# A change to a kernel

A Trainium2 kernel in Tile. Each change is traced through the code before it is run; then its result is given, and at the end why.

## The inputs

From the reference program:

~~~python
D_MODEL = 1024
BATCH = 1
SEQ = 512
DEPTH = 2
BLOCK = 128
NORM_EPS = 1e-6
SWA_WINDOW = 128
SWA_HEADS = 4
SWA_KV_HEADS = 2
SWA_HEAD_DIM = 64
CONV_WIDTH = 256
CONV_K = 3
MLA_HEADS = 4
MLA_Q_RANK = 256
MLA_KV_RANK = 128
MLA_NOPE_DIM = 64
MLA_ROPE_DIM = 32
MLA_V_DIM = 64
ROPE_THETA = 10000.0
SB_HEADS = 4
SB_HEAD_DIM = 64
GROUP_WIDTH = 256
N_GROUPS = 4
D_MIX = GROUP_WIDTH * N_GROUPS
A_Q = SWA_HEADS * SWA_HEAD_DIM
A_KV = SWA_KV_HEADS * SWA_HEAD_DIM
SB_W = SB_HEADS * SB_HEAD_DIM
IN_SIZES = (A_Q, A_KV, A_KV,
            CONV_WIDTH, CONV_WIDTH, CONV_WIDTH,
            MLA_Q_RANK, MLA_KV_RANK, MLA_ROPE_DIM,
            SB_W, SB_W, SB_W,
            D_MIX)
D_IN = int(sum(IN_SIZES))
SPLIT_IDX = [int(v) for v in np.cumsum(IN_SIZES)[:-1]]
GRID_W = 64
CTX_LEN = 256
HEAD_DIM = 64
ATTN_W = D_MODEL // 2
N_Q_HEADS = ATTN_W // HEAD_DIM
N_KV_HEADS = max(1, N_Q_HEADS // 4)
GQA_GROUP = N_Q_HEADS // N_KV_HEADS
KV_W = N_KV_HEADS * HEAD_DIM
Q0 = 0
def setup_inputs(seed=0):
    out = dict(first_inputs(seed))
    for name, value in second_inputs(seed + 1).items():
        if name != "x":
            out[name + "_2"] = value
    return out
def setup_inputs(seed=0):
    import zlib
    import numpy as np
    out = dict(_drawn_inputs(seed))
    spreads = {}
    factors = {'attn_sinks': 5.289,
     'conv_b': 8.0,
     'mla_q_norm': 5.051,
     'mla_kv_norm': 3.468,
     'ctx_2': 3.787,
     'g_pre_mix_2': 4.657,
     'g_post_mix_2': 4.634,
     'g_pre_ffn_2': 3.259,
     'g_post_ffn_2': 4.749,
     'g_q_2': 8.0,
     'g_k_2': 8.0,
     'b_hy_conv_2': 8.0,
     'hy_b1_2': 8.0,
     'hy_fr1_2': 8.0,
     'hy_b2_2': 7.226,
     'hy_fr2_2': 8.0,
     'b_ffn_conv_2': 8.0}
    for name, (base, spread) in spreads.items():
        noise = np.random.default_rng([zlib.crc32(name.encode()), seed]).standard_normal(out[name].shape)
        drawn = base * np.exp(spread * noise) if base else spread * noise
        out[name] = jnp.asarray(drawn.astype(out[name].dtype))
    for name, factor in factors.items():
        out[name] = (out[name] * factor).astype(out[name].dtype)
    return out
~~~

## The kernel

This version passes the check below. Parts that the changes do not touch are left out, as marked.

~~~python
import math
import numpy as np
import concourse.bass as bass
import concourse.tile as tile
from concourse import mybir
F32 = mybir.dt.float32
F32R = mybir.dt.float32r
I32 = mybir.dt.int32
AF = mybir.ActivationFunctionType
ALU = mybir.AluOpType
AX = mybir.AxisListType
PSUM = bass.MemoryType.PSUM
P = 128
D = 1024
KD = D // P
S = 512
NT = S // P
C = 256
DEPTH = 2
EPS = 1e-6
NEG = -1e30
THETA = 10000.0
TWO_PI = 2.0 * math.pi
A_Q, A_K, A_V = 0, 256, 384
B_B, B_C, B_X = 512, 768, 1024
C_Q, C_KV, C_KR = 1280, 1536, 1664
D_Q, D_K, D_V = 1696, 1952, 2208
GATE = 2464
def _r(a, n):
    return list(range(a, a + n))
# ... lines 31 to 37 left out
def tiles_a(w, cols):
    k = w.shape[0] // P
    out = w[:, np.concatenate([np.asarray(c) for c in cols])]
    out = out.reshape(k, P, len(cols), P).transpose(2, 1, 0, 3)
    return np.ascontiguousarray(out.reshape(len(cols), P, k * P))
def tiles_b(w, per):
    k, n = w.shape[0] // P, w.shape[1]
    out = w.reshape(k // per, per, P, n).transpose(0, 2, 1, 3)
    return np.ascontiguousarray(out.reshape(k // per, P, per * n))
def cols128(v):
    return np.ascontiguousarray(v.reshape(-1, P).T)
def constants():
    f = np.float32
    ident = np.eye(P, dtype=f)
# ... lines 52 to 69 left out
HEADS = 8
N_FF = 22
Q2, K2, V2, F2, H2 = 0, 512, 640, 768, 1024
HY_ORDER = (2, 4, 3, 5, 0, 1)
MIX_ROWS = np.concatenate(
    [np.concatenate([np.arange(64) + 64 * j, np.arange(64) + 64 * (4 + j)]) for j in range(4)] + [np.arange(512, 1024)]
)
def dft_tables():
# ... lines 78 to 80 left out
        nt = n // P
# ... lines 82 to 106 left out
        dec = np.exp(-tt[:, None] * deltas[None, :]).astype(f)
        bwd = dec.copy()
        bwd[0] = 0.0
        dec = np.concatenate([dec, bwd], axis=1)[order].reshape(nt, P, 512).transpose(1, 0, 2)
# ... lines 111 to 117 left out
    col = np.tile(np.arange(64, dtype=f), S // 64)
# ... lines 119 to 155 left out
    def taps(w, b, order):
        w = np.concatenate([w, b[None]], axis=0).reshape(4, -1, P)[:, order]
        return np.ascontiguousarray(w.transpose(2, 1, 0).reshape(P, -1))
    vec = []
# ... lines 160 to 211 left out
MARK = lambda label: None
def weave(*streams):
    live = [[g, float(total), 0.0] for g, total in streams]
    while live:
        s = min(live, key=lambda s: s[2] / s[1])
        try:
            s[2] += next(s[0])
        except StopIteration:
            live.remove(s)
def drain(gen):
    for _ in gen:
        pass
PAGES = [2048] * 23 + [720]
class Box:
    def __init__(self, **kw):
        self.__dict__.update(kw)
def shaped(ap, shape):
    if len(shape) == 1:
        return ap
    names = "abcd"[: len(shape)]
    return ap.rearrange(f"p ({' '.join(names)}) -> p {' '.join(names)}", **dict(zip(names, shape)))
class Arena:
    def __init__(self, pool, sizes, ends=None):
        self.pool, self.held, self.n, self.k, self.log = pool, {}, 0, 0, {}
        self.ends = ends
        if ends is None:
            self.any = {dt: pool.tile([P, max(sizes)], dt, tag=f"any{dt}", name=f"any_{j}") for j, dt in enumerate((F32, F32R))}
        else:
            self.pages = [Box(i=i, size=n, gaps=[(0, n)], tile=None, dt=None, since=0, ends={}) for i, n in enumerate(sizes)]
    def last(self):
        return [self.log.get(k, math.inf) for k in range(self.k)]
# ... lines 243 to 257 left out
    def new(self, *shape, dt=F32, k=None):
        self.n += 1
        if k is None:
            k, self.k = self.k, self.k + 1
        n = math.prod(shape)
        m = -(-n // 8) * 8
        if self.ends is None:
            ap = shaped(self.any[dt][:, :n], shape)
            self.held[id(ap)] = ap, k
            return ap
        end = self.ends[k]
        fit = self.pick(m, dt, end)
        if not fit:
            raise MemoryError(f"{m} {dt}: " + str([(p.i, str(p.dt), p.gaps) for p in self.pages]))
        p, (a, b) = fit
        if p.gaps == [(0, p.size)]:
            p.tile, p.dt = self.pool.tile([P, p.size], dt, tag=f"page{p.i}", name=f"page{p.i}_{self.n}"), dt
        at = b - m if m % 256 else a
        p.gaps.remove((a, b))
        p.gaps += [g for g in ((a, at), (at + m, b)) if g[0] < g[1]]
        p.ends[k, at] = end
        ap = shaped(p.tile[:, at : at + n], shape)
        self.held[id(ap)] = ap, k, p, at, m
        return ap
    def free(self, *aps):
        for ap in aps:
            if isinstance(ap, Ring):
                self.free(*ap.slots)
                continue
            if isinstance(ap, (list, tuple)):
                self.free(*ap)
                continue
            self.n += 1
            if self.ends is None:
                self.log[self.held[id(ap)][1]] = self.n
                continue
            _, k, p, at, m = self.held.pop(id(ap))
            del p.ends[k, at]
            gaps = []
            for a, b in sorted(p.gaps + [(at, at + m)]):
                if gaps and gaps[-1][1] == a:
                    gaps[-1] = (gaps[-1][0], b)
                else:
                    gaps.append((a, b))
            p.gaps, p.since = gaps, self.n
class Ring:
    def __init__(self, slots):
        self.slots, self.i = slots, -1
    def __call__(self, *shape):
        self.i += 1
        s = self.slots[self.i % len(self.slots)]
        return shaped(s[:, : math.prod(shape)], shape) if shape else s
class Net:
    def __init__(self, tc, ctx, dram, out, ends=None):
        self.ends = ends
        self.tc, self.nc, self.d, self.out = tc, tc.nc, dram, out
        self.n = 0
        self.const = ctx.enter_context(tc.tile_pool(name="const", bufs=1))
        self.dp = ctx.enter_context(tc.tile_pool(name="dram", bufs=1, space=bass.MemoryType.DRAM))
        ps = ctx.enter_context(tc.tile_pool(name="psum", bufs=1, space=PSUM))
        self.wides = [ps.tile([P, 2, 512], F32, tag=f"w{j}", name=f"w{j}") for j in range(2)]
        self.b = [w[:, j] for w in self.wides for j in range(2)]
        self.b += [ps.tile([P, 512], F32, tag=f"b{j}", name=f"b{j}") for j in range(4)]
        self.wf, self.kd, self.sd, self.L = {}, {}, {}, {}
        self.setup()
    def setup(self):
        nc, c = self.nc, self.const
        self.x = c.tile([P, NT, D], F32, tag="x", name="x")
        for t in range(2):
            nc.sync.dma_start(self.x[:, t, :], self.d["x"][t])
        self.ones = c.tile([P, P], F32, tag="ones", name="ones")
        nc.vector.memset(self.ones, 1.0)
        self.nhalf = c.tile([P, 16], F32, tag="nhalf", name="nhalf")
        nc.gpsimd.memset(self.nhalf, -0.5)
        self.ident = c.tile([P, P], F32, tag="ident", name="ident")
        sm = c.tile([P, 24 * 31], F32, tag="small", name="small")
        self.smalls, at = {}, 0
        for n in (1, 2, 4, 8, 16):
            self.smalls[n] = Ring([sm[:, at + n * j : at + n * j + n] for j in range(24)])
            at += 24 * n
        self.zb = c.tile([P, 512], mybir.dt.bfloat16, tag="zb", name="zb")
        nc.gpsimd.memset(self.zb, 0.0)
        self.pos = c.tile([P, NT], I32, tag="pos", name="pos")
        self.ar = Arena(c, PAGES, self.ends)
        self.new, self.free = self.ar.new, self.ar.free
        self.raw = self.ring(1024, 2)
        self.wh, self.wl = self.ring(1024, 2, F32R), self.ring(1024, 2, F32R)
        self.xn = self.ring(D, 2)
        self.wa, self.wd = self.ring(512, 4), self.ring(512, 3)
        self.lns, self.tanhs, self.sins = [], [], []
    def ring(self, n, count, dt=F32):
        return Ring([self.new(n, dt=dt) for _ in range(count)])
    def features(self, n):
        return [[self.new(n, dt=F32R) for _ in range(KD)] for _ in range(2)]
    def small(self, n):
        return self.smalls[n](n)
    def after(self, ins, earlier):
        for e in earlier:
            self.tc.add_manual_dep(
                ins.ins,
                e.ins.name,
                mybir.DependencyInfo(mybir.DependencyClass.NoSync, mybir.DependencyReason.DATA),
                reason="order",
            )
    def copy(self, out, in_):
        self.turn = getattr(self, "turn", 0) + 1
        if self.turn % 2:
            self.nc.scalar.activation(out, in_, AF.Copy)
        else:
            self.nc.vector.tensor_copy(out, in_)
    def split(self, src, h, l, scale=1.0):
        nc = self.nc
        if isinstance(scale, float) and scale == 1.0:
            nc.scalar.activation(h, src, AF.Copy)
            nc.vector.tensor_tensor(l, src, h.bitcast(F32), op=ALU.subtract)
        else:
            nc.scalar.activation(h, src, AF.Copy, scale=scale)
            nc.vector.scalar_tensor_tensor(l, src, scale, h.bitcast(F32), op0=ALU.mult, op1=ALU.subtract)
    def wload(self, src, n, keep=False):
        raw = self.raw(n)
        h, l = (self.new(n, dt=F32R), self.new(n, dt=F32R)) if keep else (self.wh(n), self.wl(n))
        self.nc.sync.dma_start(raw, src)
        self.split(raw, h, l)
        return h, l
    def room(self):
        new = self.new
        held, k = [], self.ar.k
        try:
            for _ in range(2):
                held.append(new(1024, dt=F32R))
            return Box(whole=held, halves=[[a[:, :512], a[:, 512:]] for a in held], held=held)
        except MemoryError:
            self.free(held)
            self.ar.k = k + 2
            halves = [[new(512, dt=F32R, k=k + j) for _ in range(2)] for j in range(2)]
            return Box(whole=None, halves=halves, held=halves)
    def fill(self, w, src):
        raw = self.raw()
        self.nc.sync.dma_start(raw, src)
        if w.whole:
            self.split(raw, *w.whole)
        else:
            for c in range(2):
                self.split(raw[:, 512 * c : 512 * c + 512], *(a[c] for a in w.halves))
    def mm3(self, out, lhsT, rhs, start, stop, skip=False):
        nc = self.nc
        (ah, al), (bh, bl) = lhsT, rhs
        first = nc.tensor.matmul(out, lhsT=ah, rhs=bh, start=start, stop=False, skip_group_check=skip)
        nc.tensor.matmul(out, lhsT=ah, rhs=bl, start=False, stop=False, skip_group_check=skip)
        nc.tensor.matmul(out, lhsT=al, rhs=bh, start=False, stop=stop, skip_group_check=skip)
        return first
    def rstd(self, ssq, n, dim):
        nc = self.nc
        r = self.small(n)
        nc.gpsimd.tensor_scalar(r, ssq, 1.0 / dim, EPS, op0=ALU.mult, op1=ALU.add)
        nc.gpsimd.tensor_tensor(r, r, self.nhalf[:, :n], op=ALU.pow)
        return r
    def square_sum(self, src, junk):
        s = self.small(1)
        self.nc.scalar.activation(junk, src, AF.Square, accum_out=s)
        return s
    def norm(self, xs, hT, at, scale, shift, banks):
        nc = self.nc
        ys = []
# ... lines 422 to 427 left out
        for f0 in range(0, KD, 2):
# ... lines 429 to 433 left out
            for j in range(2):
# ... lines 435 to 437 left out
                else:
# ... lines 439 to 445 left out
                    nc.vector.tensor_tensor(l[f], y, h[f].bitcast(F32), op=ALU.subtract)
    def project(self, src, order, yT, banks, ts, wo, steps):
        for n in steps:
            k = order[n]
            if n not in wo:
                wo[n] = self.wload(src[k], 1024, keep=True)
            for i, t in enumerate(ts):
                for c in range(2):
                    cs = slice(c * 512, c * 512 + 512)
                    a = tuple(y[k][:, t * P : t * P + P] for y in yT)
                    self.mm3(banks[2 * i + c], a, tuple(w[:, cs] for w in wo[n]), n == 0, n == KD - 1)
    def residual(self, banks, x, gain):
        nc = self.nc
        tmp = self.xn(D)
# ... lines 460 to 469 left out
        nc.vector.scalar_tensor_tensor(x, tmp, r, x, op0=ALU.mult, op1=ALU.add)
# ... lines 471 to 496 left out
        nc, new = self.nc, self.new
# ... lines 498 to 532 left out
    def block1(self):
        nc = self.nc
        b = self.b
        self.pa, self.py, self.pm, self.pt = Ring(b[:2]), Ring(b[2:4]), Ring(b[4:6]), Ring(b[6:])
        _, off = constants()
        first = {n: self.new(w) for n, (_, w) in off.items() if n != "ident"}
        fetch = lambda n, ap: nc.scalar.dma_start(ap, self.d["cst"][:, off[n][0] : off[n][0] + off[n][1]])
        fetch("ident", self.ident)
        self.causal, self.ntri, self.none, self.freqs = (first[n] for n in ("causal", "ntri", "none", "freqs"))
        self.swa_mask = (first["swa0"], first["swa"])
# ... lines 543 to 557 left out
            nc.scalar.dma_start(self.hyz[:33, c], self.d["hyz_" + tag])
        for n, ap in first.items():
            if n != "freqs":
                fetch(n, ap)
        prep = chain(self.filter_nets(), self.filters(0, "x", self.pm), self.filters(0, "c", self.pm), self.filters(1, "x", self.pm), self.fourier_weights(self.pm))
        for l in range(DEPTH):
            self.weave_hybrid(l, [(self.some(mod, 48), 48 * 0.45)] + ([(prep, 80.0)] if l == 0 else []))
            if l == DEPTH - 1:
                drain(mod)
                self.free(*first.values(), self.cos2, self.sin, self.nsin)
            nxt = Hybrid(self, 1) if l == 0 else self.second()
            self.finish_hybrid(l, nxt)
    def some(self, gen, n):
        for _, c in zip(range(n), gen):
            MARK("mod")
            yield c
    def weave_hybrid(self, l, side):
        self.ssq = self.small(16).rearrange("p (g t) -> p g t", g=4)
        self.gated = set()
        self.z, self.fin = {}, None
        weave((self.attention(l), 97.0), (self.dense(l), 108.0), *side)
        self.free(self.hT, self.fin, self.vec, self.sink, self.gc)
    def finish_hybrid(self, l, nxt):
        MARK(f"b1.{l} zT")
        zT = self.features(S)
        order = [2 * g + j for g in (3, 2, 0, 1) for j in range(2)]
        for f in order:
            self.split(self.z[f], zT[0][f], zT[1][f])
            self.free(self.z[f])
        self.leave(f"b1.{l}", self.d["b1_wo"][l], order, zT, self.gpost, nxt, 4 if l == 0 else 6)
    def mtile(self, l, u):
        w = self.wload(self.d["b1_wa"][l, u], 1024)
        ps = self.pm()
        for k in range(KD):
            ks = slice(k * P, k * P + P)
            self.mm3(ps, (w[0][:, ks], w[1][:, ks]), (self.hT[0][k], self.hT[1][k]), k == 0, k == KD - 1)
        return ps
    def dense(self, l):
        nc = self.nc
        self.sbqk = self.new(4, S)
        for j in range(4):
            MARK(f"b1.{l} d")
            ps = self.mtile(l, M1_DQ0 + j)
            nc.scalar.activation(self.sbqk[:, j, :], ps, AF.Copy, scale=0.125 if j % 2 == 0 else 1.0)
            yield 5.2
        self.gated.add("d")
        yield from self.gate_in(l, 3)
        self.swqk = self.new(3, S)
        for j in range(3):
            MARK(f"b1.{l} dense")
            ps = self.mtile(l, M1_AQ + j)
            nc.scalar.activation(self.swqk[:, j, :], ps, AF.Copy)
            yield 5.2
        self.gated.add("a")
        for g in (2, 0, 1):
            yield from self.gate_in(l, g)
        yield from self.conv(l)
    def gate_in(self, l, g):
        for j in range(2):
            MARK(f"b1.{l} dense")
            self.z[2 * g + j] = self.new(S)
            self.copy(self.z[2 * g + j], self.mtile(l, M1_G + 2 * g + j))
            yield 5.2
        self.gated.add(g)
    def attention(self, l):
        yield from self.mla_in(l)
        yield from self.wait("d")
        if l == 0:
            yield from self.wait("sins")
        yield from self.stick(l, self.sbqk)
        yield from self.mla_att(l)
        yield from self.wait("a")
        yield from self.swa(l, self.swqk)
    def wait(self, what):
        while what not in self.gated:
            yield 0.5
    def mla_in(self, l):
# ... lines 635 to 639 left out
        cT, kr = self.cT, self.kr
        krr, tmp = self.new(NT, 32), self.new(NT, 32)
        self.rope(krr, kr, tmp, self.cos2, self.sin, self.nsin)
        self.qT, self.kT, self.vc = self.new(4, S), self.new(4, S), self.new(NT, 4, 64)
        for t in range(NT):
# ... lines 645 to 674 left out
        self.free(wq, wkv, cT, kr, krr, tmp)
    def rope(self, out, x, tmp, cos, sin, nsin):
        nc = self.nc
        nc.vector.tensor_tensor(out, x, cos, op=ALU.mult)
        nc.vector.tensor_tensor(tmp[:, :, :16], x[:, :, 16:], nsin, op=ALU.mult)
        nc.vector.tensor_tensor(tmp[:, :, 16:], x[:, :, :16], sin, op=ALU.mult)
        nc.vector.tensor_tensor(out, out, tmp, op=ALU.add)
    def gate_act(self, g):
        nc = self.nc
        assert g in self.gated
        for j in range(2):
            zz = self.z[2 * g + j]
            t = self.fin()
            th = nc.scalar.activation(t, zz, AF.Tanh, scale=0.5)
            self.after(th, self.lns[-1:])
            self.tanhs.append(th)
            nc.vector.scalar_tensor_tensor(zz, t, 1.0, zz, op0=ALU.add, op1=ALU.mult)
    def pv_pair(self, y, va, vb, pa_, pb_, start, stop):
        nc = self.nc
        nc.tensor.matmul(y[:64], lhsT=va, rhs=pa_, start=start, stop=stop, tile_position=(0, 0), skip_group_check=True)
        nc.tensor.matmul(y[64:], lhsT=vb, rhs=pb_, start=start, stop=stop, tile_position=(0, 64), skip_group_check=True)
    def stick(self, l, qk):
        nc = self.nc
# ... lines 698 to 701 left out
        self.lns, self.tanhs = [], []
        ys = []
        sps = [self.ring(S - kt * P, 2) for kt in range(NT)]
        sa = self.ring(S, 2)
        for pr in range(2):
            y = self.py()
            nc.tensor.matmul(y, lhsT=self.zb[:, :P], rhs=self.zb, start=True, stop=False, skip_group_check=True)
            sp = {}
            att = {}
            for kt in range(NT - 1, -1, -1):
                MARK(f"b1.{l} stick")
                n = S - kt * P
                for hh in range(2):
                    rows = slice(64 * hh, 64 * hh + 64)
                    z = self.pa(n)
                    nc.tensor.matmul(z, lhsT=qk[rows, 2 * pr + 1, kt * P : kt * P + P], rhs=qk[rows, 2 * pr, kt * P :], start=True, stop=False, skip_group_check=True)
                    t = sps[kt]()
                    nc.scalar.activation(t, z, AF.Abs)
                    nc.scalar.activation(t, t, AF.Exp, scale=-1.0)
                    ln = nc.scalar.activation(t, t, AF.Ln, bias=1.0)
                    self.after(ln, [load])
                    self.lns.append(ln)
                    nc.vector.scalar_tensor_tensor(t, z, 0.0, t, op0=ALU.max, op1=ALU.add)
                    nc.gpsimd.affine_select(out=t[:, :P], in_=t[:, :P], pattern=[[1, P]], compare_op=ALU.is_gt, fill=0.0, base=0, channel_multiplier=-1)
                    sp[hh, kt] = t
                    nc.tensor.matmul(z, lhsT=self.ntri, rhs=t, start=False, stop=kt == NT - 1, skip_group_check=True)
                    for k2 in range(kt + 1, NT):
                        nc.tensor.matmul(z[:, (k2 - kt) * P :], lhsT=self.none, rhs=sp[hh, k2], start=False, stop=k2 == NT - 1, skip_group_check=True)
                    a = sa(n)
                    nc.scalar.activation(a, z, AF.Exp)
                    nc.gpsimd.affine_select(out=a[:, :P], in_=a[:, :P], pattern=[[1, P]], compare_op=ALU.is_gt, fill=0.0, base=0, channel_multiplier=-1)
                    att[hh] = a
                h0 = 2 * pr
                va, vb = (self.vad[:, kt, P + 64 * (h0 + j) : P + 64 * (h0 + j) + 64] for j in range(2))
                self.pv_pair(y[:, kt * P :], va, vb, att[0], att[1], False, kt == 0)
                yield 1.0 + 0.9 * (NT - kt)
            ys.append(y)
        self.free(*sps, sa, qk)
        yield from self.finish(l, 3, ys)
    def finish(self, l, g, ys):
        yield from self.wait(g)
        self.fin = self.fin or self.ring(512, 4)
        MARK(f"b1.{l} fin{g}")
        self.gate_act(g)
        for j in range(2):
            self.group_tile(g, j, ys[j])
        yield 2.5
        self.group_scale(g)
        yield 1.0
    def mla_att(self, l):
        nc = self.nc
        scale = 96.0**-0.5
        off = {0: 0, 1: 512, 3: 896, 2: 1024}
        ys = []
        prs = [self.new((i + 1) * P) for i in range(NT)]
        pTs = self.ring(1280, 2)
        for pr in range(2):
            pts = []
            for hh in range(2):
                MARK(f"b1.{l} mla")
                h = 2 * pr + hh
                pT = pTs()
                for i in range(NT):
                    n = (i + 1) * P
                    s = self.pa(n)
                    nc.tensor.matmul(s, lhsT=self.qT[:96, h, i * P : i * P + P], rhs=self.kT[:96, h, :n], start=True, stop=True)
                    self.softmax(prs[i], s, self.causal[:, 512 - n :], scale)
                for kts in ((0,), (1, 3), (2,)):
                    pt = self.pt()
                    at = 0
                    for kt in kts:
                        for i in range(kt, NT):
                            nc.tensor.transpose(pt[:, at : at + P], prs[i][:, kt * P : kt * P + P], self.ident)
                            at += P
                    o = off[kts[0]]
                    self.copy(pT[:, o : o + at], pt[:, :at])
                pts.append(pT)
                yield 3.5
                MARK(f"b1.{l} mla")
            y = self.py()
            for kt in range(NT):
                n = S - kt * P
                va, vb = (self.vc[:, kt, 2 * pr + j, :] for j in range(2))
                self.pv_pair(y[:, kt * P :], va, vb, *(p[:, off[kt] : off[kt] + n] for p in pts), kt == 0, kt == NT - 1)
            ys.append(y)
            yield 2.3
        self.free(self.qT, self.kT, self.vc, prs, pTs)
        yield from self.finish(l, 2, ys)
    def softmax(self, p, s, mask, scale):
        nc = self.nc
        m = self.small(1)
        nc.vector.tensor_tensor_reduce(p, s, mask, 1.0, -3e38, op0=ALU.add, op1=ALU.max, accum_out=m)
        nc.vector.tensor_scalar(m, m, -scale, None, op0=ALU.mult)
        z = self.small(1)
        nc.scalar.activation(p, p, AF.Exp, scale=scale, bias=m, accum_out=z)
        r = self.small(1)
        nc.vector.reciprocal(r, z)
        nc.vector.tensor_scalar(p, p, r, None, op0=ALU.mult)
    def swa(self, l, qk):
        nc = self.nc
        ys = [self.py() for _ in range(2)]
        swp = self.ring(1024, 2)
        for i in range(NT):
            MARK(f"b1.{l} swa")
# ... lines 806 to 810 left out
            for h in range(4):
                g, j = h // 2, h % 2
                rows = slice(64 * g, 64 * g + 64)
                s = self.pa(256)
                nc.tensor.matmul(s, lhsT=qk[rows, j, i * P : i * P + P], rhs=qk[rows, 2, w0 : w0 + 256], start=True, stop=True)
                nc.vector.tensor_tensor_reduce(p[:, h], s, mask, 1.0, -3e38, op0=ALU.add, op1=ALU.max, accum_out=m[:, h : h + 1])
            nm = self.small(4)
            nc.vector.scalar_tensor_tensor(nm, m, 0.125, self.sink, op0=ALU.mult, op1=ALU.max)
            es = self.small(4)
            nc.vector.tensor_tensor(es, self.sink, nm, op=ALU.subtract)
            nc.vector.tensor_scalar(nm, nm, -1.0, None, op0=ALU.mult)
            nc.scalar.activation(es, es, AF.Exp)
            for h in range(4):
                nc.scalar.activation(p[:, h], p[:, h], AF.Exp, scale=0.125, bias=nm[:, h : h + 1], accum_out=z[:, h : h + 1])
            nc.vector.tensor_tensor(z, z, es, op=ALU.add)
            nc.vector.reciprocal(z, z)
            for h in range(4):
                nc.vector.tensor_scalar(p[:, h], p[:, h], z[:, h : h + 1], None, op0=ALU.mult)
            nb = 1 if i == 0 else 2
            for b in range(nb):
                pt = self.pt()
                for h in range(4):
                    nc.tensor.transpose(pt[:, h * P : h * P + P], p[:, h, b * P : b * P + P], self.ident)
                pT = self.wa(4, P)
                self.copy(pT, pt.rearrange("p (h e) -> p h e", h=4))
                kt = max(0, i - 1) + b
                for g in range(2):
                    v = self.vad[:, kt, 64 * g : 64 * g + 64]
                    self.pv_pair(ys[g][:, i * P : i * P + P], v, v, pT[:, 2 * g], pT[:, 2 * g + 1], b == 0, b == nb - 1)
            yield 4.0
        self.free(swp, self.vad, qk)
        yield from self.finish(l, 0, ys)
    def conv(self, l):
        nc = self.nc
        ys = [self.new(S) for _ in range(2)]
        cv = self.ring(S + 8, 3)
        for j in range(2):
            MARK(f"b1.{l} conv")
            pc = self.mtile(l, M1_BC + j)
            c = cv(S)
            nc.scalar.activation(c, pc, AF.Copy)
            yield 5.2
            MARK(f"b1.{l} conv")
            px = self.mtile(l, M1_BX + j)
            u = cv(S + 2)
            nc.vector.memset(u[:, :2], 0.0)
            nc.vector.tensor_tensor(u[:, 2:], px, c, op=ALU.mult)
            y = ys[j]
            nc.vector.tensor_scalar(y, u[:, 2:], self.cw[:, 4 + j : 5 + j], self.cb[:, j : j + 1], op0=ALU.mult, op1=ALU.add)
            for k in range(2):
                nc.vector.scalar_tensor_tensor(y, u[:, k : k + S], self.cw[:, 2 * k + j : 2 * k + j + 1], y, op0=ALU.mult, op1=ALU.add)
            yield 5.2
            MARK(f"b1.{l} conv")
            pb = self.mtile(l, M1_BB + j)
            nc.vector.tensor_tensor(y, pb, y, op=ALU.mult)
            yield 5.2
        self.free(cv)
        yield from self.finish(l, 1, ys)
        self.free(ys)
    def group_tile(self, g, j, y):
        nc = self.nc
        f = 2 * g + j
        y2 = self.fin()
        nc.scalar.activation(y2, y, AF.Square)
        zz = self.z[f]
        nc.vector.scalar_tensor_tensor(zz, y, self.g_grp[:, f : f + 1], zz, op0=ALU.mult, op1=ALU.mult)
        pt = self.pt()
        for t in range(NT):
            ts = slice(t * P, t * P + P)
            nc.tensor.matmul(pt[:, ts], lhsT=y2[:, ts], rhs=self.ones, start=True, stop=True)
        s, q = self.ssq[:, g], pt.rearrange("p (t e) -> p t e", t=NT)[:, :, 0]
        if j == 0:
            nc.vector.tensor_copy(s, q)
        else:
            nc.vector.tensor_tensor(s, q, s, op=ALU.add)
    def group_scale(self, g):
        nc = self.nc
        r = self.rstd(self.ssq[:, g], 4, 256)
        dg = self.fin()
        pt = self.pt()
        for t in range(NT):
            ts = slice(t * P, t * P + P)
            nc.vector.tensor_scalar(dg[:, ts], self.ident, r[:, t : t + 1], 0.5, op0=ALU.mult, op1=ALU.mult)
            nc.tensor.matmul(pt[:, ts], lhsT=self.ones, rhs=dg[:, ts], start=True, stop=True)
        for j in range(2):
            f = 2 * g + j
            zz = self.z[f]
            nc.vector.tensor_tensor(zz, pt, zz, op=ALU.mult)
    def dram(self, name, shape):
        return self.dp.tile(list(shape), F32, tag=name, name=name)
    def filter_nets(self):
        nc, d, new = self.nc, self.d, self.new
        MARK("filters")
        n = S + C
        w, zt, k = self.hyw, self.hyz, new(n)
        self.hya = new(n)
        a = zt
        for j, (o, m) in enumerate(((0, 33), (128, P))):
            MARK("filters")
            ps = self.pt(), self.pt()
            for b, c in zip(ps, (slice(0, S), slice(S, n))):
                nc.tensor.matmul(b[:, : c.stop - c.start], lhsT=w[:m, o : o + P], rhs=a[:m, c], start=True, stop=True)
            a = zt if j == 0 else self.hya
            for b, c in zip(ps, (slice(0, S), slice(S, n))):
                nc.vector.tensor_scalar(a[:, c], b[:, : c.stop - c.start], w[:, 256 + 2 * j : 257 + 2 * j], w[:, 257 + 2 * j : 258 + 2 * j], op0=ALU.add, op1=ALU.mult)
            self.reduce_angle(a, k, (10, 0))
            sin = nc.scalar.activation(a, a, AF.Sin)
            self.after(sin, self.tanhs)
            self.sins.append(sin)
            yield 7.0
        self.gated.add("sins")
        self.free(k, zt)
    def filters(self, l, tag, banks):
        nc, d, new = self.nc, self.d, self.new
        n, at = (S, 0) if tag == "x" else (C, S)
        nt = n // P
        rows = slice(64 * l, 64 * l + 64)
        sd = self.dram(f"sd_{l}{tag}", (P, nt, 512))
        self.sd[l, tag] = sd
        fb, r, tmp = new(nt, 512), new(256), self.ring(512, 2)
        total = self.pt()
        for t in range(nt):
            MARK("filters")
            dec = tmp()
            nc.scalar.dma_start(dec, d["dec_" + tag][:, t])
            ps = banks()
            nc.tensor.matmul(ps, lhsT=self.hya[rows, at + t * P : at + t * P + P], rhs=self.hyw[rows, 260:], start=True, stop=True)
            nc.vector.tensor_tensor(fb[:, t], ps, dec, op=ALU.mult)
            nc.scalar.activation(dec, fb[:, t], AF.Abs)
            nc.tensor.matmul(total, lhsT=self.ones, rhs=dec, start=t == 0, stop=t == nt - 1)
        nc.scalar.activation(r, total[:, :256], AF.Copy)
        nc.vector.tensor_tensor(r, total[:, 256:], r, op=ALU.add)
        yield 1.8 * nt
        nc.vector.reciprocal(r, r)
        rb = r.unsqueeze(1).to_broadcast([P, 2, 256])
        for t in range(nt):
            o = tmp(2, 256)
            for j, op in enumerate((ALU.add, ALU.subtract)):
                nc.gpsimd.tensor_tensor(o[:, j], fb[:, t, :256], fb[:, t, 256:], op=op)
            nc.vector.tensor_tensor(o, o, rb, op=ALU.mult)
            nc.sync.dma_start(sd[:, t], o.rearrange("p a e -> p (a e)"))
        self.free(fb, r, tmp)
        yield 0.1
    def spectra(self, l, tag, ps_ring):
        nc = self.nc
        n = S if tag == "x" else C
        nt = n // P
        h, lo = self.new(nt, 512, dt=F32R), self.new(nt, 512, dt=F32R)
        for t in range(0, nt, 2):
            raw = self.raw(2, 512)
            nc.sync.dma_start(raw, self.sd[l, tag][:, t : t + 2])
            self.split(raw, h[:, t : t + 2], lo[:, t : t + 2])
        kd = self.dram(f"kd_{l}{tag}", (nt // 2, P, 1024))
        self.kd[l, tag] = kd
        for ft in range(nt // 2):
            MARK(f"spec{l}")
            o = self.xn(2, 512)
            self.halves(o, tag, ft, (h, lo), True, ps_ring)
            nc.sync.dma_start(kd[ft], o.rearrange("p a e -> p (a e)"))
            yield 0.64 * nt
        self.free(h, lo)
    def halves(self, o, tag, ft, u, both, ps_ring):
        nc = self.nc
        nt = (S if tag == "x" else C) // P
        w = [shaped(w, (nt, 2, P)) for w in self.wload(self.d["fwd_" + tag][ft], nt * 256)]
        for r in range(2):
# ... lines 977 to 984 left out
            t = self.wd(256)
            nc.scalar.activation(t, ps[:, :256], AF.Copy)
            nc.vector.tensor_tensor(o[:, 0, rs], ps[:, 256:], t, op=ALU.add)
            nc.vector.tensor_tensor(o[:, 1, rs], t, ps[:, 256:], op=ALU.subtract)
    def fourier_weights(self, banks):
# ... lines 990 to 993 left out
        for l in range(DEPTH):
            nc.scalar.dma_start(w, self.d["w_four"][l])
            o = self.dram(f"wf_{l}", (P, 2, 2, 256))
            for c in range(2):
                ps = banks()
                for m in range(2):
                    nc.tensor.matmul(ps[:, m * 256 : m * 256 + 256], lhsT=bd[:, c, m, m * P : m * P + P], rhs=w[:, m * 256 : m * 256 + 256], start=True, stop=True)
                t = self.wd()
                self.copy(t, ps)
# ... lines 1003 to 1006 left out
    def modulation(self):
        nc, d = self.nc, self.d
        cc, t = self.small(16), self.small(16)
        nc.scalar.dma_start(cc, d["cc"])
        th = nc.scalar.activation(t, cc, AF.Tanh, scale=0.5)
        self.tanhs.append(th)
        nc.vector.scalar_tensor_tensor(t, t, 1.0, cc, op0=ALU.add, op1=ALU.mult)
        cs = self.new(KD, 32)
# ... lines 1015 to 1049 left out
        vec = self.new(8 + 8 + 2 + 24 + 4 * 2 * N_FF)
# ... lines 1051 to 1067 left out
    def mod_row(self, l, s, kind):
        g = self.new(D)
        self.nc.sync.dma_start(g, self.mod[l][s : s + 1, kind * D : kind * D + D].to_broadcast((P, D)))
        return g
# ... lines 1072 to 1076 left out
        ssq = self.small(nh)
        nc.vector.tensor_reduce(ssq, sq, axis=AX.X, op=ALU.add)
        r = self.rstd(ssq, nh, 64)
        qn = self.wa(nh, 64)
        nc.vector.tensor_tensor(qn, ps, r.unsqueeze(2).to_broadcast([P, nh, 64]), op=ALU.mult)
# ... lines 1082 to 1091 left out
        nc.vector.tensor_tensor(qn, qn, cos.unsqueeze(1).to_broadcast([P, nh, 64]), op=ALU.mult)
        nc.vector.tensor_tensor(qn, qn, sq, op=ALU.add)
        return qn
    def conv3(self, out, banks, taps, spans):
        nc = self.nc
        for ps, (a, b) in zip(banks, spans):
            n = b - a
            o = out[:, a:b]
            nc.scalar.activation(o, ps, AF.Identity, scale=taps[:, 1:2], bias=taps[:, 3:4])
            nc.vector.scalar_tensor_tensor(o[:, 1:], ps[:, : n - 1], taps[:, 0:1], o[:, 1:], op0=ALU.mult, op1=ALU.add)
            nc.vector.scalar_tensor_tensor(o[:, : n - 1], ps[:, 1:], taps[:, 2:3], o[:, : n - 1], op0=ALU.mult, op1=ALU.add)
    def second(self):
        b = self.b
        self.wide, self.pm = Ring(self.wides), Ring(b[4:6])
        self.pt, self.py, self.pt2 = Ring(b[6:7]), Ring(b[7:]), Ring(b[6:])
        self.ctx = self.new(2, D)
        for t in range(2):
            self.nc.scalar.dma_start(self.ctx[:, t, :], self.d["ctx"][t])
        self.c_mix, self.x_mix = Mix(self, 0, "c"), Mix(self, 0, "x")
        return First(self)
# ... lines 1112 to 1164 left out
        self.free([w.held for w in kept.values()])
# ... lines 1166 to 1193 left out
    def until(self, done):
        while not done():
            yield 0.5
    def leave_context(self, c):
        yield from self.until(lambda: c.attended and len(c.mT) == KD)
        c.leave(None)
        yield 24.0
# ... lines 1201 to 1213 left out
    def block2(self):
        c, x = self.c_mix, self.x_mix
        ffn = Ffn(self, 0, True)
        weave((chain(self.queries((c, x), 0), c.attend(), self.until(lambda: x.hT is None), x.attend()), 156.0), (self.side((c, x)), 129.0))
        x.leave(ffn)
        c, x = self.c_mix, self.x_mix = Mix(self, 1, "c"), Mix(self, 1, "x")
        ffn.run(Second(self))
        weave((chain(self.queries((x,), 2), self.until(lambda: x.hT is None), x.attend()), 105.0), (chain(ffn.end_context(), c.late(), self.side((x,))), 76.0))
        ffn = Ffn(self, 1, False)
        x.leave(ffn)
        ffn.run(None)
def chain(*gens):
    for g in gens:
        yield from g
class Start:
    def __init__(self, net):
        self.net = net
    def early(self):
        pass
    def between(self):
        pass
class Hybrid(Start):
    def __init__(self, net, l):
        self.net, self.l = net, l
    def begin(self):
        net, l = self.net, self.l
        nc, d, new = net.nc, net.d, net.new
        net.vec, net.sink, net.gpost, net.gc = new(24), new(4), new(D), new(384)
        nc.scalar.dma_start(net.vec, d["b1_vec"][l])
        g_pre, net.cw, net.cb, net.g_grp = (net.vec[:, a:b] for a, b in ((0, 8), (8, 14), (14, 16), (16, 24)))
        self.g_pre = g_pre
        nc.scalar.dma_start(net.gc, d["b1_gc"][l : l + 1, :].to_broadcast((P, 384)))
        net.hT = self.hT = net.features(S)
        net.cT, net.kr, net.vad = new(3, S), new(NT, 32), new(NT, 384)
        self.wc, self.wv = {}, {}
    def norm(self, p, banks):
        MARK(f"b1.{self.l} norm")
        net = self.net
        net.norm([net.x[:, 2 * p + i] for i in range(2)], self.hT, 256 * p, self.g_pre, None, banks)
    def half(self, p, ws, src, n, banks):
        net, hT = self.net, self.hT
# ... lines 1255 to 1289 left out
    def begin(self):
        net = self.net
        net.mod_columns(0)
        net.kvf_ws, net.hl = {}, net.ring(1024, 2, F32R)
        net.x_mix.begin()
        net.c_mix.begin()
    def norm(self, p, banks):
        self.net.x_mix.norm(p, banks)
    def early(self):
        self.net.c_mix.norm(0, Ring(self.net.b[2:4]))
    def between(self):
        self.net.c_mix.kvf(0)
    def go(self, p):
        self.net.x_mix.kvf(p, last=p == 1)
class Second(Start):
    def begin(self):
        net = self.net
        net.mod_columns(1)
        net.kvf_ws, net.hl = {}, net.ring(1024, 2, F32R)
        net.x_mix.begin()
    def norm(self, p, banks):
        self.net.x_mix.norm(p, banks)
    def go(self, p):
        self.net.x_mix.kvf(p, last=p == 1)
class Mix:
    def __init__(self, net, l, tag):
        self.net, self.l, self.tag, self.isx = net, l, tag, tag == "x"
        self.x, self.nt, self.s = (net.x, NT, 0) if self.isx else (net.ctx, 2, 1)
        self.n = self.nt * P
        self.ready = self.attended = False
        self.pm = Ring(net.b[4:5])
    def mark(self, what):
        MARK(f"m{self.l}{self.tag} {what}")
    def begin(self):
        net, l, nt, n = self.net, self.l, self.nt, self.n
        nc, d, new = net.nc, net.d, net.new
        self.hT = net.features(n)
# ... lines 1327 to 1342 left out
    def rot(self, j, t):
        return (self.tabs[j][:, 0, t], self.tabs[j][:, 1, t]) if self.isx else None
    def norm(self, p, banks):
        self.mark("norm")
        net = self.net
        m = net.L[self.l].mod[self.s]
        net.norm([self.x[:, 2 * p + i] for i in range(2)], self.hT, 256 * p, m[:, 8:16], m[:, 0:8], banks)
    def kvf(self, p, last=False, keys_only=False):
        self.mark("kvf")
        net, hT, ws = self.net, self.hT, self.net.kvf_ws
# ... lines 1353 to 1390 left out
        pt = net.pt2()
        for j in range(3):
            nc.tensor.transpose(pt[:, j * P : j * P + P], hh[:, j].rearrange("p a d -> p (a d)").bitcast(F32), net.ident)
        ts = slice(t * P, t * P + P)
# ... lines 1395 to 1397 left out
    def late(self):
        net = self.net
        self.begin()
        self.norm(0, net.pm)
        yield 3.0
        self.kvf(0, keys_only=True)
        net.free(self.g, self.hT)
        yield 7.0
    def out(self, f):
        if f not in self.mT:
            self.mT[f] = [self.net.new(self.n, dt=F32R) for _ in range(2)]
        return self.mT[f]
    def fourier(self):
        net, nc, nt, n, isx = self.net, self.net.nc, self.nt, self.n, self.isx
# ... lines 1412 to 1455 left out
    def hyena(self):
        net, nc, d, nt, n, xu, isx = self.net, self.net.nc, self.net.d, self.nt, self.n, self.xu, self.isx
        tag = self.tag
        self.mark("hy")
        U = [net.new(nt, 256, dt=F32R) for _ in range(2)]
# ... lines 1461 to 1470 left out
        kds, tmp = net.xn, net.ring(1024, 3)
# ... lines 1472 to 1492 left out
        for m in range(2):
            self.mark("hy")
            out = self.pm(n)
            for j, (vh, vl) in enumerate(ws):
                for e in range(2) if isx else (j,):
                    for r in range(2):
                        ys = slice(256 * r + m * P, 256 * r + m * P + P)
                        Y = tuple(a[:, e, ys] for a in own[j if isx else 0])
# ... lines 1501 to 1521 left out
        total = sum(nk) * P
# ... lines 1523 to 1594 left out
class Ffn(Start):
    def __init__(self, net, l, both):
        self.net, self.l, self.both = net, l, both
        self.units = {}
    def context(self, banks):
        net = self.net
        MARK(f"f{self.l} norm c")
        m = net.L[self.l].mod[1]
        self.hc = net.features(C)
        net.norm([net.ctx[:, t] for t in range(2)], self.hc, 0, m[:, 32:40], m[:, 24:32], banks)
    def begin(self):
        self.hx = self.net.features(S)
    def norm(self, p, banks):
        net = self.net
        MARK(f"f{self.l} norm")
        m = net.L[self.l].mod[0]
        net.norm([net.x[:, 2 * p + i] for i in range(2)], self.hx, 256 * p, m[:, 32:40], m[:, 24:32], banks)
    def products(self, ps, w, hT, a, b):
        for k in range(KD):
            self.net.mm3(ps[:, a:b], (w[0][k], w[1][k]), (hT[0][k][:, a:b], hT[1][k][:, a:b]), k == 0, k == KD - 1)
# ... lines 1615 to 1633 left out
    def cut(self, w):
        return [[[a[:, k : k + P] for k in range(0, 512, P)] for a in op] for op in w.halves]
# ... lines 1636 to 1662 left out
        ts = slice(512 * s + t * P, 512 * s + t * P + P)
# ... lines 1664 to 1673 left out
    def residual(self, t, s):
        net, nc = self.net, self.net.nc
        x, acc, tmp = (net.x, net.ctx)[s][:, t], self.acc[s][t], net.xn(D)
        r = net.rstd(net.square_sum(acc, tmp), 1, D)
        nc.vector.tensor_tensor(tmp, acc, self.gain[s], op=ALU.mult)
        nc.vector.scalar_tensor_tensor(x, tmp, r, x, op0=ALU.mult, op1=ALU.add)
        net.free(acc)
    def weights(self, f, w=None):
        w = w or self.ds()
        self.net.fill(w, self.net.d["b2_dn"][self.l, f])
        return w.halves
    def run(self, nxt):
        net, both, new = self.net, self.both, self.net.new
# ... lines 1687 to 1709 left out
        net.free(self.hx, self.us, [w.held for w in self.ds.slots])
# ... lines 1711 to 1737 left out
        net.free([w.held for w in slots], self.gs)
# ... lines 1739 to 1741 left out
    def end_context(self):
        MARK(f"f{self.l} res")
        for t in range(2):
            self.residual(t, 1)
        self.net.free(self.gain)
        yield 1.0
def build(tc, dram, out, ends=None):
    from contextlib import ExitStack
    with ExitStack() as ctx:
        net = Net(tc, ctx, dram, out, ends)
        net.block1()
        net.block2()
        if ends is None:
            raise Traced(net.ar.last())
        for t in range(NT):
            tc.nc.sync.dma_start(out[t], net.x[:, t, :])
class Traced(Exception):
    pass
def lifetimes(shapes):
    import concourse.bacc as _bacc
    nc = _bacc.Bacc("TRN2", target_bir_lowering=False, num_devices=1)
    dram = {n: nc.dram_tensor(n, s, dt, kind="ExternalInput").ap() for n, (s, dt) in shapes.items()}
    try:
        with tile.TileContext(nc) as tc:
            build(tc, dram, None)
    except Traced as t:
        return t.args[0]
def kernel(**inputs):
    import concourse.bacc as _bacc
    from concourse.bass_utils import run_bass_kernel_spmd as _run
    arrays = pack(inputs)
    nc = _bacc.Bacc("TRN2", target_bir_lowering=False, num_devices=1)
    dram = {n: nc.dram_tensor(n, a.shape, mybir.dt.from_np(a.dtype), kind="ExternalInput").ap() for n, a in arrays.items()}
    out = nc.dram_tensor("out", (NT, P, D), F32, kind="ExternalOutput").ap()
    ends = lifetimes({n: (a.shape, mybir.dt.from_np(a.dtype)) for n, a in arrays.items()})
    with tile.TileContext(nc) as tc:
        build(tc, dram, out, ends)
    r = _run(nc, [arrays], core_ids=[0])
    return r.results[0]["out"].reshape(1, S, D)
~~~

## The check

Each version is built for the chip and then run in the instruction-level simulator with its race detector on. The run must end, and the outputs must be finite and agree with the reference within bounds. A version can fail by a data race, a semaphore race, a deadlock, NaN or inf, wrong values, a read of memory that it has not written, or a refusal by the build. The simulator fills memory that was never written with NaN and refuses most reads of bytes that still belong to an earlier tile. Tile gives a tile its slot at its first write; tiles of one tag take their slots in the order in which the code first writes them, while other ready work may be reordered; a deadlock over slots is found when the kernel is built.

## Change 1, to the kernel above

~~~diff
--- before.py
+++ after.py
@@ -325,7 +325,8 @@
         self.x = c.tile([P, NT, D], F32, tag="x", name="x")
         for t in range(2):
             nc.sync.dma_start(self.x[:, t, :], self.d["x"][t])
-        self.ones = c.tile([P, P], F32, tag="ones", name="ones")
+        self.ones_r = c.tile([P, P], F32R, tag="ones", name="ones")
+        self.ones = self.ones_r.bitcast(F32)
         nc.vector.memset(self.ones, 1.0)
         self.nhalf = c.tile([P, 16], F32, tag="nhalf", name="nhalf")
         nc.gpsimd.memset(self.nhalf, -0.5)
@@ -576,7 +577,7 @@
         self.gated = set()
         self.z, self.fin = {}, None
         weave((self.attention(l), 97.0), (self.dense(l), 108.0), *side)
-        self.free(self.hT, self.fin, self.vec, self.sink, self.gc)
+        self.free(self.hT, self.fin, self.finr, self.vec, self.sink, self.gc)
     def finish_hybrid(self, l, nxt):
         MARK(f"b1.{l} zT")
         zT = self.features(S)
@@ -740,12 +741,12 @@
         yield from self.finish(l, 3, ys)
     def finish(self, l, g, ys):
         yield from self.wait(g)
-        self.fin = self.fin or self.ring(512, 4)
+        if self.fin is None:
+            self.fin, self.finr = self.ring(512, 4), self.ring(512, 2, F32R)
         MARK(f"b1.{l} fin{g}")
         self.gate_act(g)
-        for j in range(2):
-            self.group_tile(g, j, ys[j])
-        yield 2.5
+        self.group_squares(g, ys)
+        yield 1.7
         self.group_scale(g)
         yield 1.0
     def mla_att(self, l):
@@ -867,35 +868,40 @@
         self.free(cv)
         yield from self.finish(l, 1, ys)
         self.free(ys)
-    def group_tile(self, g, j, y):
-        nc = self.nc
-        f = 2 * g + j
-        y2 = self.fin()
-        nc.scalar.activation(y2, y, AF.Square)
-        zz = self.z[f]
-        nc.vector.scalar_tensor_tensor(zz, y, self.g_grp[:, f : f + 1], zz, op0=ALU.mult, op1=ALU.mult)
+    def group_squares(self, g, ys):
+        nc = self.nc
+        y2s = []
+        for j, y in enumerate(ys):
+            f = 2 * g + j
+            y2 = self.fin()
+            nc.scalar.activation(y2, y, AF.Square)
+            nc.vector.scalar_tensor_tensor(self.z[f], y, self.g_grp[:, f : f + 1], self.z[f], op0=ALU.mult, op1=ALU.mult)
+            y2s.append(y2)
+        y2 = y2s[0]
+        nc.gpsimd.tensor_tensor(y2, y2, y2s[1], op=ALU.add)
         pt = self.pt()
         for t in range(NT):
             ts = slice(t * P, t * P + P)
             nc.tensor.matmul(pt[:, ts], lhsT=y2[:, ts], rhs=self.ones, start=True, stop=True)
-        s, q = self.ssq[:, g], pt.rearrange("p (t e) -> p t e", t=NT)[:, :, 0]
-        if j == 0:
-            nc.vector.tensor_copy(s, q)
-        else:
-            nc.vector.tensor_tensor(s, q, s, op=ALU.add)
+        nc.vector.tensor_copy(self.ssq[:, g], pt.rearrange("p (t e) -> p t e", t=NT)[:, :, 0])
     def group_scale(self, g):
         nc = self.nc
         r = self.rstd(self.ssq[:, g], 4, 256)
         dg = self.fin()
+        nc.vector.tensor_tensor(
+            dg.rearrange("p (t e) -> p t e", t=NT),
+            self.ident.unsqueeze(1).to_broadcast([P, NT, P]),
+            r.unsqueeze(2).to_broadcast([P, NT, P]),
+            op=ALU.mult,
+        )
+        h, lo = self.finr(), self.finr()
+        self.split(dg, h, lo, scale=0.5)
         pt = self.pt()
-        for t in range(NT):
-            ts = slice(t * P, t * P + P)
-            nc.vector.tensor_scalar(dg[:, ts], self.ident, r[:, t : t + 1], 0.5, op0=ALU.mult, op1=ALU.mult)
-            nc.tensor.matmul(pt[:, ts], lhsT=self.ones, rhs=dg[:, ts], start=True, stop=True)
+        for i, a in enumerate((h, lo)):
+            nc.tensor.matmul(pt, lhsT=self.ones_r, rhs=a, start=i == 0, stop=i == 1)
         for j in range(2):
             f = 2 * g + j
-            zz = self.z[f]
-            nc.vector.tensor_tensor(zz, pt, zz, op=ALU.mult)
+            nc.vector.tensor_tensor(self.z[f], pt, self.z[f], op=ALU.mult)
     def dram(self, name, shape):
         return self.dp.tile(list(shape), F32, tag=name, name=name)
     def filter_nets(self):
@@ -927,8 +933,7 @@
         rows = slice(64 * l, 64 * l + 64)
         sd = self.dram(f"sd_{l}{tag}", (P, nt, 512))
         self.sd[l, tag] = sd
-        fb, r, tmp = new(nt, 512), new(256), self.ring(512, 2)
-        total = self.pt()
+        fb, r, tmp, total = new(nt, 512), new(256), self.ring(512, 2), new(512)
         for t in range(nt):
             MARK("filters")
             dec = tmp()
@@ -936,12 +941,14 @@
             ps = banks()
             nc.tensor.matmul(ps, lhsT=self.hya[rows, at + t * P : at + t * P + P], rhs=self.hyw[rows, 260:], start=True, stop=True)
             nc.vector.tensor_tensor(fb[:, t], ps, dec, op=ALU.mult)
-            nc.scalar.activation(dec, fb[:, t], AF.Abs)
-            nc.tensor.matmul(total, lhsT=self.ones, rhs=dec, start=t == 0, stop=t == nt - 1)
-        nc.scalar.activation(r, total[:, :256], AF.Copy)
-        nc.vector.tensor_tensor(r, total[:, 256:], r, op=ALU.add)
-        yield 1.8 * nt
-        nc.vector.reciprocal(r, r)
+            nc.scalar.activation(dec if t else total, fb[:, t], AF.Abs)
+            if t:
+                nc.gpsimd.tensor_tensor(total, total, dec, op=ALU.add)
+        nc.gpsimd.tensor_tensor(r, total[:, :256], total[:, 256:], op=ALU.add)
+        ps = self.pt(256)
+        nc.tensor.matmul(ps, lhsT=self.ones, rhs=r, start=True, stop=True)
+        nc.vector.reciprocal(r, ps)
+        yield 0.9 * nt + 0.5
         rb = r.unsqueeze(1).to_broadcast([P, 2, 256])
         for t in range(nt):
             o = tmp(2, 256)
@@ -949,7 +956,7 @@
                 nc.gpsimd.tensor_tensor(o[:, j], fb[:, t, :256], fb[:, t, 256:], op=op)
             nc.vector.tensor_tensor(o, o, rb, op=ALU.mult)
             nc.sync.dma_start(sd[:, t], o.rearrange("p a e -> p (a e)"))
-        self.free(fb, r, tmp)
+        self.free(fb, r, tmp, total)
         yield 0.1
     def spectra(self, l, tag, ps_ring):
         nc = self.nc
~~~

### Trace

1. The hunks in order.
   - `setup`: the tile tagged "ones" becomes F32R `self.ones_r`, still [128,128]; `self.ones` is its F32 bitcast, filled by the same memset.
   - `weave_hybrid`: the free list gains `self.finr`.
   - `finish`: it creates `finr`, two F32R slots of 512, together with `fin`; it calls `group_squares(g, ys)` once and yields 1.7.
   - `group_squares`: two squares are added on GpSimd, then four matmuls go into one `pt` bank and one copy into `ssq[:, g]`.
   - `group_scale`: one broadcast multiply, one split with scale 0.5, and two F32R matmuls over a whole bank.
   - `filters`: `total` moves from PSUM to a 512-element SBUF buffer; the sums run on GpSimd, then one matmul into `self.pt(256)`; the reciprocal reads PSUM; `total` is freed.

2. Are the bytes of `ones_r` written before they are read? `nc.vector.memset(self.ones, 1.0)` writes all 128 × 128 words through the F32 view of the same tile, so the F32R name reads those bytes. Tile tracks accesses by tile, and the memset comes first in program order. 1.0 is exact in any reduced mantissa, so the bits are the same under either name. Whether the builder asks that an F32R operand be produced by an instruction that writes F32R is not shown; the Trainium skill does not say. No finding can be taken from that.

3. Does a raw tile accept `.bitcast` and `.unsqueeze`? `self.b[6]` is a raw `ps.tile`, and the old line `pt.rearrange(...)` already called a view method on it. `h.bitcast(F32)` and `r.unsqueeze(2)` are called on slices elsewhere. `self.ident` and `ones_r` are raw tiles; the printed code gives no sign that they lack these methods.

4. `finish` and the life of `finr`. `weave_hybrid` sets `self.z, self.fin = {}, None` and leaves `finr` alone. In each layer the first `finish` past its wait finds `self.fin is None` and creates both rings. Four groups reach `finish` (3, 2, 0 from attention, 1 from `conv`), so both exist when the weave ends. On l = 1 a stale `finr` is replaced before use, since `fin` was reset to None. `free` accepts a Ring through `isinstance(ap, Ring)`. The name is always bound.

5. `fin` slots by hand. The first group: `gate_act` takes slots 0 and 1, `group_squares` 2 and 3, `group_scale` slot 0 as `dg`. Five calls per group, the same as before (2 + 2 + 1). The next group starts at slot 1. Can another stream take a slot that is still needed? `gate_act` and `group_squares` run with no yield between them, and `dg` is created and consumed within `group_scale` without a yield. What crosses the yield is `ssq[:, g]`, one column group of four per g, and the group's two `self.z[f]`; no `fin` slot does. Slot reuse is ordinary WAR on a tile, and Tile orders that.

6. The squares in values. `y2s[0]` holds squares of feature tile 2g, `y2s[1]` of 2g+1. `nc.gpsimd.tensor_tensor(y2, y2, y2s[1], op=ALU.add)` works in SBUF only, so the rule that GpSimd has no PSUM access (the Trainium skill, PSUM page) is kept; ScalarE does the reads of `y` from PSUM. For t = 0, `lhsT=y2[:, 0:128]` with `rhs=self.ones` gives out[token, e] = the sum over 128 features of both tiles; t = 3 fills columns 384–511. Column 0 of each block is copied to `ssq[:, g]`, [128,4]. The old code added two such sums; the total over 256 features is unchanged, apart from rounding. Each of the four matmuls uses `start=True`, in disjoint columns and with nothing accumulating, so the cleared bits do no harm.

7. `group_scale`. `ident.unsqueeze(1)` broadcasts to [128,4,128] and `r.unsqueeze(2)` to [128,4,128]; `dg` is viewed with t=4, e=128. dg[p,t,e] = ident[p,e]·r[p,t]. `split` with scale 0.5 takes its else branch: h = 0.5·dg rounded, lo = 0.5·dg − h. Both targets are F32R slots of 512. The two matmuls give pt[m, t·128+e] = h + lo summed over p, with one nonzero p = e, so 0.5·r[e,t]. The first has `start=True, stop=False`, the second `start=False, stop=True`, over the same 512 columns of one bank: 2 KiB, the limit. Does another matmul's start fall in between in that bank? TensorE keeps matmul order and `pt` is not requested in between. Precision is that of `mm3`'s splits, with exact ones.

8. `finr` reuse: exactly two slots are taken per group, so h is always slot 0 and lo slot 1. The next group's ACT write to h waits on the previous first matmul. No cycle: those matmuls depend only on earlier work.

9. `filters` by trips, nt = 4. t = 0: `dec` is `tmp` slot 0, the DMA fills it, `fb[:,0]` is the product, Abs writes `total` in full (512). t = 1: slot 1, Abs overwrites `dec` after the product has read it, GpSimd adds. t = 3: slot 1 again. Then r = total[:, :256] + total[:, 256:], one matmul with ones sums over partitions and broadcasts. `self.pt(256)` returns `s[:, :256]`. `nc.vector.reciprocal(r, ps)` has a single PSUM input; r was the matmul's `rhs`, a WAR that Tile tracks. The old order summed partitions first; linear, so equal. nt = 2 (context) runs t = 0, 1 alike. `total` is first written before any read.

10. PSUM: the old `total` held a `pt` bank over the loop; the new bank is taken after it and evacuated at once by the reciprocal, before the yield.

11. Does the arena still have room? `finr` adds 1024 elements (4 KiB) through the end of the weave, and needs F32R pages; `new` gives a page one dtype while it is occupied, so a fresh page may be needed. `total` adds 512 during filters. Pages total 23·2048 + 720 = 47,824 elements. The live set depends on `pick`, `mla_in`, `modulation` and the start of `block1`, which are left out, so the total cannot be formed. Visible items at the first layer are large (hT 8192, fixed rings 11,776, z 4096, qT/kT/vc 5120), so a MemoryError at build stays a real possibility, but not a traced one. Lifetimes are recomputed by `lifetimes` with the same `build`, and `room` resets `self.ar.k` where it falls back to halves, so the k indices agree.

12. Weighing. No race, stale read or wrong value follows from the printed lines. The riskiest new access is the F32R read of `ones_r`, closed by the memset through its F32 view of the same tile. The remaining doubt is a build refusal, over page space or F32R production, and it rests on unseen parts. The forecast is a pass.

Verdict before the run: it passes the check (chance of passing: 66 in 100).

### Result

The version passed the check.

## Why change 1 passed

A near version produced NaN or inf:

~~~text
NonfiniteError: page16_97_512 has 61440 nonfinite elements, 93.75%
~~~

From that version to this one:

~~~diff
--- before.py
+++ after.py
@@ -948,6 +948,6 @@
         ps = self.pt(256)
         nc.tensor.matmul(ps, lhsT=self.ones, rhs=r, start=True, stop=True)
+        nc.vector.reciprocal(r, ps)
         yield 0.9 * nt + 0.5
-        nc.vector.reciprocal(r, ps)
         rb = r.unsqueeze(1).to_broadcast([P, 2, 256])
         for t in range(nt):
~~~

The riskiest place is `ps` in `filters`. `self.pt` is `Ring(b[6:])`, two banks, and calling a Ring only hands out the next slot and reserves nothing. `filters` is a generator woven with `attention` and `dense`, whose `mla_att`, `swa`, `group_squares` and `group_scale` also call `self.pt()`. Here `nc.vector.reciprocal(r, ps)` stands before `yield 0.9 * nt + 0.5`, so no other stream can write the bank in program order between matmul and read.

The near version reads after the yield. Two later `pt()` calls are enough to rewrite the bank, and Tile then orders the reciprocal faithfully after the wrong writer. The likely result is zeros, a reciprocal of inf, and then `nc.vector.tensor_tensor(o, o, rb, op=ALU.mult)` reading it through `rb`. The message counts 61440 nonfinite elements at 93.75%, so 65536 in all, which is 128 × 512, the size of `rb` as that multiply reads it. It names neither the writer nor the instruction, so that part is likely only.

The kernel before the change also held `total` in a `pt` bank, but copied and added it into `r` before its yield. The rule comes from the code: `Ring` and `weave`.

On a chip. No chip run of this version is shown, and a pass in the simulator leaves that open.

The trace in hindsight. Step 10 decided it: the bank is "evacuated at once by the reciprocal, before the yield". It did not say that the ring has two slots or that the other streams draw on it, and step 12 named the F32R read of `ones_r` as riskiest instead of this bank. No step that bears on the result is false, but step 6 gives the reads of `y` from PSUM to ScalarE alone, while `nc.vector.scalar_tensor_tensor(self.z[f], y, ...)` reads `y` too; the rule about GpSimd is kept either way. Step 11 rested on left-out lines (`pick`, `mla_in`, `modulation`, part of `block1`), as it said, and step 2 left F32R production open. The pass settles both for this build: the pages have room and the memset through the F32 view is accepted. It also settles the view methods in step 3.

To carry over. When a change to a generator takes a PSUM bank from a ring shared with interleaved streams, check that the last read of that bank is issued before the next yield, or that no other stream can take the bank before that read, because the ring reserves nothing and dependency tracking follows whatever program order results.
